# A change to a kernel

A Trainium2 kernel in raw Bass. Each change is traced through the code before it is run; then its result is given, and at the end why.

## The inputs

From the reference program:

~~~python
D_MODEL = 1024
BATCH = 1
SEQ = 1024
DEPTH = 1
N_MIXERS = 2
EPS = 1e-6
GDN_QK_HEADS = 8
GDN_V_HEADS = 16
GDN_HEAD_DIM = 128
GDN_CONV = 4
GDN_CHUNK = 64
GDN_QK_W = GDN_QK_HEADS * GDN_HEAD_DIM
GDN_V_W = GDN_V_HEADS * GDN_HEAD_DIM
GDN_CONV_W = 2 * GDN_QK_W + GDN_V_W
GDN_IN = GDN_CONV_W + GDN_V_W + 2 * GDN_V_HEADS
NSA_HEADS = 16
NSA_GROUPS = 4
NSA_HPG = NSA_HEADS // NSA_GROUPS
NSA_HEAD_DIM = 64
NSA_CMP_LEN = 32
NSA_CMP_STRIDE = 16
NSA_SLC_LEN = 64
NSA_TOP_K = 8
NSA_WINDOW = 512
NSA_QBLOCK = 128
NSA_Q_W = NSA_HEADS * NSA_HEAD_DIM
NSA_KV_W = NSA_GROUPS * NSA_HEAD_DIM
NSA_IN = 2 * NSA_Q_W + 6 * NSA_KV_W + 3 * NSA_HEADS
REL_BUCKETS = 32
REL_MAX_DIST = 128
NEG_INF = -1e30
N_HEADS_A = 4
HEAD_DIM_A = 64
W_A = N_HEADS_A * 2 * HEAD_DIM_A
N_HEADS_B = 4
HEAD_DIM_B = D_MODEL // 8
W_B = N_HEADS_B * HEAD_DIM_B
CONV_W = 4
Q_BLOCK = 128
MLSTM_CHUNK = 64
N_IN = 4 * W_A + 5 * W_B + 2 * N_HEADS_B + 2 * D_MODEL
_drawn_inputs = setup_inputs
def setup_inputs(seed=0):
    out = dict(first_inputs(seed))
    for name, value in second_inputs(seed + 1).items():
        if name != "x":
            out[name + "_2"] = value
    return out
def setup_inputs(seed=0):
    import zlib
    import numpy as np
    out = dict(_drawn_inputs(seed))
    spreads = {}
    factors = {'ada_b': 3.06}
    for name, (base, spread) in spreads.items():
        noise = np.random.default_rng([zlib.crc32(name.encode()), seed]).standard_normal(out[name].shape)
        drawn = base * np.exp(spread * noise) if base else spread * noise
        out[name] = jnp.asarray(drawn.astype(out[name].dtype))
    for name, factor in factors.items():
        out[name] = (out[name] * factor).astype(out[name].dtype)
    return out
~~~

## The kernel

This version passes the check below. Parts that the changes do not touch are left out, as marked.

~~~python
from contextlib import ExitStack
import numpy as np
import concourse.bass as bass
from concourse import mybir
F32 = mybir.dt.float32
F32R = mybir.dt.float32r
ALU = mybir.AluOpType
ACT = mybir.ActivationFunctionType
AX = mybir.AxisListType.X
P = 128
D = 1024
T = 1024
# ... lines 13 to 16 left out
QK_HEADS = 8
V_HEADS = 16
DH = 128
# ... lines 20 to 29 left out
TAPS = 4
# ... lines 31 to 37 left out
def stage_norm(nc, ctx, io, keep):
# ... lines 39 to 41 left out
    with own:
        sem = lambda name: ctx.enter_context(nc.semaphore(name))
# ... lines 44 to 77 left out
        with nc.Block() as block:
# ... lines 79 to 99 left out
            def _(act):
# ... lines 101 to 110 left out
                for i in range(2):
                    nc.scalar.activation(rinv[:, i * HALF:(i + 1) * HALF], ps_ss[i][:], ACT.Ln,
                                         scale=1.0 / D, bias=keep["eps"][:, 0:1]).then_inc(ln_done, 1)
                act.wait_ge(ln_done, 2)
                nc.scalar.activation(rinv[:], rinv[:], ACT.Exp, scale=-0.5).then_inc(rinv_done, 1)
                act.wait_ge(mod_done, 3)
                for k in range(KD):
# ... lines 118 to 120 left out
                    nc.scalar.activation(h[:, k % 3, :], x_sb[:, k, :], ACT.Identity,
                                         scale=gain[:, k:k + 1], bias=mod[:, k:k + 1]).then_inc(h_done, 1)
            @block.tensor
            def _(pe):
# ... lines 125 to 131 left out
                for part, (bank, n) in enumerate(((ps_mod, 2 * KD), (ps_gate, KD))):
                    pe.wait_ge(acc_done, 2 * KD - 1 + part)
                    for m in range(n):
                        at = (2 * KD * part + m) * P
                        last = nc.tensor.matmul(bank[:, m:m + 1], acc[:, at:at + P], keep["ones"][:, 0:1],
                                                start=True, stop=True)
                    last.then_inc(mod_ready, 1)
            @block.vector
            def _(dve):
                def add_up(k):
                    dve.wait_ge(ada_in[k % RING], 16 * (k // RING + 1))
                    for part, cut in enumerate((slice(0, 2 * D), slice(2 * D, 3 * D))):
                        if k == 0:
                            nc.vector.tensor_scalar(acc[:, cut], ada[:, 0, cut], cond[:, 0:1], None, ALU.mult
                                                    ).then_inc(acc_done, 1)
                        else:
                            dve.wait_ge(acc_done, 2 * (k - 1) + part + 1)
                            nc.vector.scalar_tensor_tensor(acc[:, cut], ada[:, k % RING, cut], cond[:, k:k + 1],
                                                           acc[:, cut], ALU.mult, ALU.add).then_inc(acc_done, 1)
                nc.vector.memset(keep["eps"][:], EPS).then_inc(eps_set, 1)
                dve.wait_ge(cond_done, 1)
                add_up(0)
                add_up(1)
                dve.wait_ge(rinv_done, 1)
                for k in range(KD):
                    nc.vector.tensor_tensor(x_sb[:, k, :], x_sb[:, k, :], rinv[:], ALU.mult).then_inc(xn_done, 1)
                for k in range(2, KD):
                    add_up(k)
                dve.wait_ge(mod_ready, 1)
                nc.vector.tensor_tensor(mod[:], ps_mod[:, 0:2 * KD], ada_b[:, 0:2 * KD], ALU.add).then_inc(mod_done, 1)
                dve.wait_ge(mod_done, 1)
                nc.vector.tensor_scalar_add(gain[:], mod[:, KD:2 * KD], 1.0).then_inc(mod_done, 1)
                dve.wait_ge(mod_done, 2)
                nc.vector.tensor_tensor(gain[:], gain[:], g_col[:], ALU.mult).then_inc(mod_done, 1)
                for k in range(KD):
                    dve.wait_ge(h_done, k + 1)
                    nc.vector.tensor_copy(h_hi[:, k, :], h[:, k % 3, :]).then_inc(hi_done, 1)
                    if k % 2:
                        dve.wait_ge(hi_done, k + 1)
                        nc.vector.tensor_tensor(h_lo[:, k, :], h[:, k % 3, :], h_hi[:, k, :].bitcast(F32),
                                                ALU.subtract).then_inc(lo_done[1], 1)
                dve.wait_ge(mod_ready, 2)
                nc.vector.tensor_tensor(keep["gate"][:], ps_gate[:, 0:KD], ada_b[:, 2 * KD:3 * KD], ALU.add
                                        ).then_inc(mod_done, 1)
JOBS = 6
SLOTS = NT + 2
AHEAD = 10
def plan(i):
    jobs = (list(range(4)) if i < QK_HEADS else []) + (list(range(4, JOBS)) if i else [])
    slices = [("slice", j, h, k) for j in jobs for h in range(2) for k in range(KD)]
    out, behind = [], []
    sent = 0
    def finish(s):
        j, h = s[1:3]
        out.append(("evac", j, h))
        if h == 0:
            return
# ... lines 189 to 199 stand in the diff
                behind.append((scale, ("norm",) + w))
    def send(n):
        nonlocal sent, behind
        for _ in range(min(n, len(slices) - sent)):
            s = slices[sent]
            if s[2:] == (0, 1):
                out.append(("split", s[1]))
            elif s[2:] == (0, 2):
                out.append(("weights", s[1]))
            out.append(s)
            sent += 1
            behind = [(n - 1, x) for n, x in behind]
            out.extend(x for n, x in sorted(behind, key=lambda e: e[0]) if n <= 0)
            behind = [(n, x) for n, x in behind if n > 0]
            if s[3] == KD - 1:
                finish(s)
    g = i - 1
    if i == 0:
        send(2 * 2 * KD)
        out.extend([("gcols",), ("bcast", 0), ("edge", 0)])
        for b in range(4):
            for what in ("decay", "dexp"):
                out.append((what, 0, b))
                send(4)
        send(len(slices))
        return out + [x for n, x in sorted(behind, key=lambda e: e[0])]
    if i == 1:
        out.append(("reset", 0))
        send(2)
        out.append(("queries", 0))
        for b in range(4):
            out.extend([("gram", 0, b), ("grammul", 0, b)])
            send(2)
        for b in range(4):
            out.extend([("vcols", 0, b), ("kcols", 0, b), ("vmul", 0, b), ("kmul", 0, b)])
            send(1)
    ahead = i < QK_HEADS
    out.append(("lanes_in",))
    send(AHEAD - sent)
    for q in range(LANE_STEPS):
        out.append(("lane", q))
        send(2)
    out.append(("lanes_out",))
    send(10)
# ... lines 244 to 255 stand in the diff
        send(1)
        out.append(("solve", c))
        if ahead and odd:
            out.append(("gram", i, b))
# ... lines 260 to 275 stand in the diff
    own = ExitStack()
    with own:
        def sb(name, shape, dt=F32):
            return own.enter_context(nc.sbuf_tensor(name, shape, dt))
        def ps(name):
            return own.enter_context(nc.psum_tensor(name, [P, HALF], F32))
        sem = nc.alloc_semaphore
        h_hi, h_lo, ident, ones = keep["h_hi"], keep["h_lo"], keep["ident"], keep["ones"]
        w_raw = sb("w_raw", [P, KD * P])
        w_hi = sb("w_hi", [P, 2, KD * P], F32R)
        w_lo = sb("w_lo", [P, 2, KD * P], F32R)
        pre = sb("pre", [P, 2, TAPS - 1 + T])
        conv_w = sb("conv_w", [P, QK_HEADS, 4, TAPS])
        qv = sb("qv", [P, 3, T])
        kT = sb("kT", [P, 2, T])
        rows = sb("rows", [P, 2, 2, T])
        qd = sb("qd", [P, 2, T])
        gam = sb("gam", [P, SLOTS, 2, P])
        at = sb("at", [P, NT, 2, P])
        vb = sb("vb", [P, NT, 2, P])
        kd = sb("kd", [P, NT, 2, P])
        U = sb("U", [P, NT, 2, P])
        AL = sb("AL", [P, SUB, SUB])
        UL = sb("UL", [P, SUB, SUB])
        lane_tmp = sb("lane_tmp", [P, 64])
        fold = sb("fold", [P, 2 * SUB + 1])
        PF = sb("PF", [P, 2 * NT, BLK])
        TD = sb("TD", [P, 2 * NT, 2 * BLK])
        PM = sb("PM", [P, 2 * NT, 2 * BLK])
        nsq = sb("nsq", [P, HALF])[:]
        nrm = sb("nrm", [P, HALF])[:]
        S = sb("S", [P, 2, P])
        Dl = sb("Dl", [P, 2, P])
        vn = sb("vn", [P, 2, P])
        oT = sb("oT", [P, 2, 2, P])
        tri = sb("tri", [P, P])
        cols = sb("cols", [P, NT, 64])
        eg = sb("eg", [P, NT, V_HEADS])
        nbe = sb("nbe", [P, NT, V_HEADS])
        edl = sb("edl", [P, NT, 2])
        gl = sb("gl", [P, NT, 2])
        adt = sb("adt", [P, 2])
        qbias = sb("qbias", [P, 2])
        p_job = [ps("p_job0"), ps("p_job1")]
        p_mone, p_mtwo, p_turn, p_pre = ps("p_mone"), ps("p_mtwo"), ps("p_turn"), ps("p_pre")
        p_read, p_write = ps("p_read"), ps("p_write")
        grow = vb[:].rearrange("p a b c -> p (a b c)")[:, 0:T]
        gt0 = vb[:].rearrange("p a b c -> p (a b c)")[:, T:2 * T]
        gt1 = kd[:].rearrange("p a b c -> p (a b c)")[:, 0:T]
        N_IT = QK_HEADS + 1
        N_JOBS = 1 + JOBS * QK_HEADS
        plans = [plan(i) for i in range(N_IT)]
        cst = sem("b_cst")
        w_in = sem("b_w_in"); w_hi_done = sem("b_w_hi"); w_lo_done = sem("b_w_lo")
        half_done = sem("b_half"); evac_done = sem("b_evac"); conv_step = sem("b_conv")
        pad_set = sem("b_pad"); silu_done = sem("b_silu")
        nsq_done = sem("b_nsq"); nss_done = sem("b_nss"); nln = sem("b_nln"); nexp = sem("b_nexp"); nmul = sem("b_nmul")
        z_stored = sem("b_zst")
        g_act = sem("b_gact"); g_dve = sem("b_gdve"); g_pe = sem("b_gpe"); g_out = sem("b_gout")
        rows_in = sem("b_rows")
        diff_done = sem("b_diff"); mask_done = sem("b_mask"); decay_done = sem("b_decay"); dbeta_done = sem("b_dbeta")
        edge_dve = sem("b_edged"); edge_act = sem("b_edgea"); gl_done = sem("b_gl"); qexp = sem("b_qexp"); qd_done = sem("b_qd")
        gram_ready = sem("b_gram"); gram_used = sem("b_gramu")
        v_ready = sem("b_vr"); vb_done = sem("b_vb"); k_ready = sem("b_kr"); kd_done = sem("b_kd")
        relayed = sem("b_relay"); lanes_zero = sem("b_lzero"); fold_set = sem("b_fold"); al_in = sem("b_alin"); eye_in = sem("b_eyein"); lane_done = sem("b_lane")
        turned = sem("b_turned"); ul_out = sem("b_ulout"); diag_in = sem("b_diag"); u_zero = sem("b_uzero")
        merge_ready = sem("b_mready"); merge_act = sem("b_mact"); merge_dve = sem("b_mdve")
        read_ready = sem("b_read"); d_done = sem("b_d"); solve_ready = sem("b_solve"); vn_done = sem("b_vn")
        write_ready = sem("b_write"); s_done = sem("b_s"); o_done = sem("b_o")
        o_stored = [sem("b_os0"), sem("b_os1")]
        N_LANE = 2 * (SUB - 1)
        N_DIAG = 16 * 2 * NB
        N_ACT, N_DVE = 9, 8
        Uu = U[:].rearrange("p c a t -> p (c a) t")
        atu = at[:].rearrange("p c a t -> p (c a) t")
        TL = AL
        def job(i, j):
            return JOBS * i - 1 + j - (4 if i == QK_HEADS else 0) if i else 1 + j
        def conv_dst(i, j):
            return (qv[:, 0, :], kT[:, i % 2, :], qv[:, 1, :], qv[:, 2, :])[j]
        def slot(i, c):
            return (NT * i + c) % SLOTS
        def gams(i, b):
            return gam[:, slot(i, 2 * b):slot(i, 2 * b) + 2]
        def before(J):
            return ((J + 1) // JOBS, (J + 1) % JOBS) if J > JOBS - 2 else (0, J - 1)
        def blk(n):
            return slice(n * BLK, (n + 1) * BLK)
        def halves(scratch, q):
            return scratch[:, q * SUB:(q + 1) * SUB, q * SUB:(q + 1) * SUB]
        def lane_rows(q):
            return slice(q * LANES, (q + 1) * LANES)
        def corner(n):
            return blk(1) if n == 1 else blk(0)
        def grid(bank, lo, hi, w, n0, n1):
            return bank[lo:hi, 0:(n1 - n0) * w].rearrange("p (u t) -> p u t", t=w)
        with nc.Block() as block:
            @block.sync
            def _(sp):
                def load(J):
                    if J >= 1:
                        sp.wait_ge(w_lo_done, J)
                    sp.dma_start(w_raw[:], io["w1"][J]).then_inc(w_in, 16)
                load(0)
                for dst, src in ((tri[:], io["tri"]), (conv_w[:], io["conv_w"]),
                                 (adt[32:48, :], io["adt"]), (fold[:], io["fold"])):
                    sp.dma_start(dst, src).then_inc(cst, 16)
                sp.wait_ge(u_zero, 1)
                for lanes in (io["u_lanes"], io["t_lanes"]):
                    sp.dma_start(lanes.rearrange("u s t -> u (s t)"),
                                 U[0:LANES].rearrange("p c a t -> p (c a t)")[:, 0:BLK * BLK]).then_inc(lanes_zero, 16)
                load(1)
                load(2)
                for i in range(N_IT):
                    g = i - 1
                    for s in plans[i]:
                        if s[0] == "weights" and 2 < job(i, s[1]) + 2 < N_JOBS:
                            load(job(i, s[1]) + 2)
                        elif s[0] == "bcast":
                            if i == 0:
                                sp.wait_ge(g_dve, 13)
                                sp.dma_start(io["grows"][0:V_HEADS, :], grow[0:V_HEADS, :]).then_inc(g_out, 16)
                                sp.dma_start(io["grows"][V_HEADS:2 * V_HEADS, :], grow[32:48, :]).then_inc(g_out, 16)
                                sp.wait_ge(g_out, 32)
                            else:
                                sp.wait_ge(dbeta_done, 4 * i)
                                sp.wait_ge(qexp, i)
                                sp.wait_ge(edge_dve, i)
                                sp.wait_ge(gl_done, i)
                            for kind in range(2):
                                for a in range(2):
                                    r = kind * V_HEADS + 2 * i + a
                                    sp.dma_start(rows[:, kind, a, :], io["grows"][r:r + 1, :].broadcast_to([P, T])
                                                 ).then_inc(rows_in, 16)
                        elif s[0] == "grammul":
                            p, b = s[1:]
                            sp.wait_ge(gram_used, 2 * (4 * p + b) + 1)
                            if p >= 1:
                                sp.wait_ge(al_in, 32 * p)
                            for n in range(NB):
                                first = n * 2 * NT + 4 * b
                                sp.dma_start(io["a_lanes"][first:first + 4].rearrange("u s t -> s u t"),
                                             atu[blk(n), 4 * b:4 * b + 4, blk(n)]).then_inc(relayed, 16)
                        elif s[0] == "lanes_in":
                            if g >= 1:
                                sp.wait_ge(ul_out, 64 * g)
                            sp.dma_start(UL[:], io["eye"]).then_inc(eye_in, 16)
                            sp.wait_ge(relayed, 16 * 4 * NB * (g + 1))
                            for q in range(2):
                                sp.dma_start(AL[lane_rows(q)], halves(io["a_lanes"], q)).then_inc(al_in, 16)
                        elif s[0] == "lanes_out":
                            sp.wait_ge(lane_done, N_LANE * (g + 1))
                            if g >= 1:
                                sp.wait_ge(diag_in, N_DIAG * g)
                            else:
                                sp.wait_ge(lanes_zero, 32)
                            for q in range(2):
                                sp.dma_start(halves(io["u_lanes"], q), UL[lane_rows(q)]).then_inc(ul_out, 16)
                            sp.wait_ge(turned, g + 1)
                            for q in range(2):
                                sp.dma_start(halves(io["t_lanes"], q), TL[lane_rows(q)]).then_inc(ul_out, 16)
                        elif s[0] == "diag_in":
                            if g >= 1:
                                sp.wait_ge(solve_ready, NT * g)
                            else:
                                sp.wait_ge(u_zero, 2)
                            sp.wait_ge(ul_out, 64 * (g + 1))
                            for n in range(NB):
                                sp.dma_start(TD[blk(n), :, corner(n)], io["t_lanes"][n * 2 * NT:(n + 1) * 2 * NT].rearrange(
                                    "u t s -> t u s")).then_inc(diag_in, 16)
                            for n in range(NB):
                                sp.dma_start(Uu[blk(n), :, blk(n)], io["u_lanes"][n * 2 * NT:(n + 1) * 2 * NT].rearrange(
                                    "u s t -> s u t")).then_inc(diag_in, 16)
                        elif s[0] == "zstore":
                            J = job(i, s[1])
                            sp.wait_ge(evac_done, 2 * J + 2)
                            sp.dma_start(io["z_scr"][2 * g + s[1] - 4], pre[:, J % 2, TAPS - 1:]).then_inc(z_stored, 16)
                        elif s[0] == "write":
                            g, c = i - 1, s[1]
                            sp.wait_ge(o_done, NT * g + c + 1)
                            sp.dma_start(io["o_scr"][2 * g:2 * g + 2, :, c * P:(c + 1) * P].rearrange("a p t -> p a t"),
                                         oT[:, c % 2]).then_inc(o_stored[c % 2], 16)
                sp.wait_ge(z_stored, 16 * V_HEADS)
                for q in range(2):
                    sp.wait_ge(o_stored[q], 16 * QK_HEADS * NT // 2)
            @block.gpsimd
            def _(pool):
                nc.gpsimd.memset(U[:], 0.0).then_inc(u_zero, 1)
                nc.gpsimd.memset(TD[:], 0.0).then_inc(u_zero, 1)
                pool.wait_ge(cst, 64)
                for i in range(N_IT):
                    g = i - 1
                    for s in plans[i]:
                        if s[0] == "decay":
                            b = s[2]
                            pool.wait_ge(diff_done, 4 * i + b + 1)
                            x = gams(i, b).rearrange("p a b c -> p (a b) c")
                            nc.gpsimd.tensor_tensor(x, x, bc(tri[:], 1, 4), ALU.add).then_inc(mask_done, 1)
                        elif s[0] == "dexp":
                            b = s[2]
                            pool.wait_ge(decay_done, 4 * i + b + 1)
                            if i >= 1:
                                pool.wait_ge(merge_ready, MERGES * g + 5)
                            else:
                                pool.wait_ge(rows_in, 64)
                            for a in range(2):
                                last = nc.gpsimd.tensor_tensor(
                                    at[:, 2 * b:2 * b + 2, a, :], gams(i, b)[:, :, a, :],
                                    rows[:, 0, a, 2 * b * P:(2 * b + 2) * P].rearrange("p (c t) -> p c t", c=2),
                                    ALU.mult)
                                if a == 1:
                                    last.then_inc(dbeta_done, 1)
                        elif s[0] == "queries":
                            pool.wait_ge(qexp, s[1] + 1)
                            pool.wait_ge(nmul, 4 * (s[1] + 1))
                            nc.gpsimd.tensor_tensor(qd[:], qd[:], bc(qv[:, 0, :], 1, 2), ALU.mult).then_inc(qd_done, 1)
            @block.scalar
            def _(act):
                def evac(J, h, func=ACT.Copy):
                    act.wait_ge(half_done, 2 * J + h + 1)
                    nc.scalar.activation(pre[:, J % 2, TAPS - 1 + h * HALF:TAPS - 1 + (h + 1) * HALF], p_job[h][:],
                                         func).then_inc(evac_done, 1)
                act.wait_ge(cst, 64)
                nc.scalar.preload_act_table_set(EXP_LN)
                nc.scalar.activation(adt[32:48, 0:1], adt[32:48, 0:1], ACT.Exp).then_inc(g_act, 1)
                act.wait_ge(pad_set, 5)
                evac(0, 0)
                evac(0, 1)
                act.wait_ge(evac_done, 2)
                nc.scalar.activation(gt0[0:16, :], pre[0:16, 0, TAPS - 1:], ACT.Exp, scale=-1.0).then_inc(g_act, 1)
                nc.scalar.activation(gt0[32:48, :], pre[32:48, 0, TAPS - 1:], ACT.Identity,
                                     bias=adt[32:48, 1:2]).then_inc(g_act, 1)
                act.wait_ge(g_dve, 3)
                nc.scalar.activation(gt1[32:48, :], gt1[32:48, :], ACT.Exp).then_inc(g_act, 1)
                act.wait_ge(g_act, 4)
                nc.scalar.activation(gt1[32:48, :], gt1[32:48, :], ACT.Ln, bias=1.0).then_inc(g_act, 1)
                for i in range(N_IT):
                    g = i - 1
                    for s in plans[i]:
                        if s[0] == "evac":
                            j, h = s[1:]
                            J = job(i, j)
                            if h == 0:
                                if J == 2:
                                    act.wait_ge(g_act, 3)
                                elif J > 2:
                                    it, jt = before(J - 2)
                                    if jt < 4:
                                        act.wait_ge(conv_step, 16 * it + 4 * (jt + 1))
                                    else:
                                        act.wait_ge(z_stored, 16 * (2 * (it - 1) + jt - 3))
                            evac(J, h, ACT.Silu if j >= 4 else ACT.Copy)
                        elif s[0] == "gcols":
                            act.wait_ge(g_pe, 1)
                            nc.scalar.activation(cols[:].rearrange("p a b -> p (a b)"), p_turn[:], ACT.Copy
                                                 ).then_inc(g_act, 1)
                            act.wait_ge(g_act, 6)
                            nc.scalar.activation(eg[:], cols[:, :, 32:48], ACT.Exp).then_inc(g_act, 1)
                        elif s[0] == "tap" and s[2] == 0:
                            j = s[1]
                            dst = conv_dst(i, j)
                            act.wait_ge(evac_done, 2 * job(i, j) + 2)
                            if i >= 1 and j == 0:
                                act.wait_ge(gram_ready, 4 * i)
                                act.wait_ge(qd_done, i)
                            if i >= 1 and j >= 2:
                                act.wait_ge(v_ready, 4 * i)
                            if i >= 2 and j == 1:
                                act.wait_ge(read_ready, NT * (i - 1))
                                act.wait_ge(k_ready, 4 * (i - 1))
                            nc.scalar.activation(dst, pre[:, job(i, j) % 2, 0:T], ACT.Copy, scale=conv_w[:, i, j, 0:1]
                                                 ).then_inc(conv_step, 1)
                        elif s[0] == "silu":
                            j = s[1]
                            act.wait_ge(conv_step, 16 * i + 4 * (j + 1))
                            nc.scalar.activation(conv_dst(i, j), conv_dst(i, j), ACT.Silu).then_inc(silu_done, 1)
                        elif s[0] == "nsquare":
                            w, h = s[1:]
                            m = 4 * i + 2 * w + h
                            src = (qv[:, 0, :] if w == 0 else kT[:, i % 2, :])[:, h * HALF:(h + 1) * HALF]
                            act.wait_ge(silu_done, 4 * i + w + 1)
                            if m >= 1:
                                act.wait_ge(nss_done, m)
                            nc.scalar.activation(nsq, src, ACT.Square).then_inc(nsq_done, 1)
                        elif s[0] == "norm":
                            w, h = s[1:]
                            m = 4 * i + 2 * w + h
                            act.wait_ge(nss_done, m + 1)
                            if m >= 1:
                                act.wait_ge(nmul, m)
                            if m % 2 == 0:
                                nc.scalar.preload_act_table_set(EXP_LN)
                            nc.scalar.activation(nrm, p_pre[:], ACT.Ln, bias=keep["eps"][:, 0:1]).then_inc(nln, 1)
                            act.wait_ge(nln, m + 1)
                            nc.scalar.activation(nrm, nrm, ACT.Exp, scale=-0.5,
                                                 bias=qbias[:, w:w + 1]).then_inc(nexp, 1)
                        elif s[0] == "dexp":
                            b = s[2]
                            act.wait_ge(mask_done, 4 * i + b + 1)
                            x = gams(i, b).rearrange("p a b c -> p (a b c)")
                            nc.scalar.activation(x, x, ACT.Exp).then_inc(decay_done, 1)
                        elif s[0] == "edge":
                            act.wait_ge(edge_dve, s[1] + 1)
                            nc.scalar.activation(edl[:], edl[:], ACT.Exp).then_inc(edge_act, 1)
                        elif s[0] == "reset":
                            p = s[1]
                            if p >= 1:
                                act.wait_ge(s_done, 17 * p)
                            act.wait_ge(rows_in, 64 * (p + 1))
                            nc.scalar.activation(gl[:], rows[:, 1, :, P - 1::P].rearrange("p a c -> p c a"),
                                                 ACT.Exp).then_inc(gl_done, 1)
                        elif s[0] == "queries":
# ... lines 588 to 592 left out
                        elif s[0] == "merge":
# ... lines 594 to 603 left out
                            elif q == 3:
                                nc.scalar.activation(TD[32:64, :, 0:BLK], grid(p_turn, 32, 64, BLK, 0, 16),
                                                     ACT.Copy, scale=-1.0).then_inc(merge_act, 1)
                                nc.scalar.activation(Uu[0:32, :, 32:64], grid(p_turn, 0, 32, BLK, 0, 16),
                                                     ACT.Copy, scale=-1.0).then_inc(merge_act, 1)
# ... lines 609 to 611 left out
                            elif q == 5:
                                nc.scalar.activation(Uu[0:64, 0:8, 64:128], grid(p_turn, 0, 64, 2 * BLK, 0, 8),
                                                     ACT.Copy, scale=-1.0).then_inc(merge_act, 1)
# ... lines 615 to 630 left out
            def _(pe):
# ... lines 632 to 646 left out
                for i in range(N_IT):
                    g = i - 1
                    for s in plans[i]:
# ... lines 650 to 677 left out
                        elif s[0] == "vcols":
# ... lines 679 to 692 left out
                        elif s[0] == "kcols":
# ... lines 694 to 704 left out
                        elif s[0] == "merge":
# ... lines 706 to 729 left out
                            elif q == 2:
                                for u in range(2 * NT):
                                    for r, bank in enumerate((p_mone, p_mtwo)):
# ... lines 733 to 791 left out
            def _(dve):
# ... lines 793 to 800 left out
                for q in range(2):
                    nc.vector.memset(pre[:, q, 0:TAPS - 1], 0.0).then_inc(pad_set, 1)
# ... lines 803 to 829 left out
                for i in range(N_IT):
                    g = i - 1
                    for s in plans[i]:
# ... lines 833 to 838 left out
                        elif s[0] == "tap" and s[2]:
# ... lines 840 to 842 left out
                            nc.vector.scalar_tensor_tensor(dst, pre[:, job(i, j) % 2, q:q + T], conv_w[:, i, j, q:q + 1], dst,
# ... lines 844 to 850 left out
                        elif s[0] == "decay":
# ... lines 852 to 873 left out
                        elif s[0] == "reset":
# ... lines 875 to 879 left out
                        elif s[0] == "grammul":
# ... lines 881 to 888 left out
                        elif s[0] == "vmul":
# ... lines 890 to 899 left out
                        elif s[0] == "kmul":
# ... lines 901 to 987 left out
def stage_out(nc, ctx, io, keep):
    own = ExitStack()
    with own:
        def sb(name, shape, dt=F32):
            return own.enter_context(nc.sbuf_tensor(name, shape, dt))
        sem = nc.alloc_semaphore
        h_hi, h_lo, ones, eps, ident = (keep[n] for n in ("h_hi", "h_lo", "ones", "eps", "ident"))
        y2_hi = sb("y2_hi", [P, V_HEADS - KD, T], F32R)
        y2_lo = sb("y2_lo", [P, V_HEADS - KD, T], F32R)
# ... lines 997 to 1013 left out
        total = ob[:, 1:3, :]
# ... lines 1015 to 1025 left out
        steps = [(q, n) for q in range(len(CH_PASS)) for n in range(V_HEADS)]
        first_ch = [sum(CH_PASS[:q]) for q in range(len(CH_PASS))]
        with nc.Block() as block:
            @block.sync
            def _(sp):
# ... lines 1031 to 1039 left out
                for m in range(len(steps)):
                    if m < V_HEADS:
# ... lines 1042 to 1044 left out
                        sp.dma_start(zb[:, m % 3, :], io["z_scr"][m]).then_inc(oz_in[m % 3], 16)
# ... lines 1046 to 1055 left out
            def _(pool):
                def add_squares(k):
                    for r in range(2):
# ... lines 1059 to 1061 left out
                        if k:
                            nc.gpsimd.tensor_tensor(total[:, r, :], total[:, r, :], sq[:, r, :], ALU.add
                                                    ).then_inc(added, 1)
                for m, (q, n) in enumerate(steps):
# ... lines 1066 to 1082 left out
            def _(act):
                def squares(k):
                    act.wait_ge(bank_used, 2 * (k + 1))
                    for r in range(2):
                        if k >= 2:
                            act.wait_ge(added, 2 * (k - 2) + r + 1)
                        else:
                            act.wait_ge(ylo_done, V_HEADS)
                            act.wait_ge(ss_done, V_HEADS)
                        dst = sq[:, r, :] if k else total[:, r, :]
                        nc.scalar.activation(dst, x1[:, k, :], ACT.Square,
                                             scale=(fg[:, k:k + 1] if r else 1.0)).then_inc(sq2, 1)
                nc.scalar.preload_act_table_set(EXP_LN)
                for n in range(V_HEADS + 1):
                    if n < V_HEADS:
# ... lines 1098 to 1101 left out
                    if n >= 1:
# ... lines 1103 to 1106 left out
                        for i in range(2):
                            nc.scalar.activation(rinv[:, i * HALF:(i + 1) * HALF], p_ss[i][:], ACT.Ln,
                                                 scale=1.0 / DH, bias=eps[:, 0:1]).then_inc(ln_done, 1)
                        act.wait_ge(ln_done, 2 * m + 2)
                        nc.scalar.activation(rinv[:], rinv[:], ACT.Exp, scale=-0.5).then_inc(rinv_done, 1)
                for k in range(KD):
                    squares(k)
                act.wait_ge(y_done, V_HEADS)
                act.wait_ge(ss2, 2)
                for i in range(2):
                    nc.scalar.activation(rinv[:, i * HALF:(i + 1) * HALF], p_ss[i][:], ACT.Ln, scale=1.0 / D,
                                         bias=eps[:, 0:1]).then_inc(ln2, 1)
                act.wait_ge(ln2, 2)
                nc.scalar.activation(rinv[:], rinv[:], ACT.Exp, scale=-0.5).then_inc(ri2, 1)
# ... lines 1121 to 1123 left out
                nc.scalar.activation(rin2, rin2, ACT.Exp, scale=-0.5).then_inc(ri2, 1)
# ... lines 1125 to 1132 left out
            def _(pe):
# ... lines 1134 to 1142 left out
                for m, (q, n) in enumerate(steps):
                    if q == 0 and n + 1 < V_HEADS:
# ... lines 1145 to 1147 left out
                    for c in range(CH_PASS[q]):
                        hi, lo = w_hi[:, m % 2, c * P:(c + 1) * P], w_lo[:, m % 2, c * P:(c + 1) * P]
                        for i in range(2):
# ... lines 1151 to 1156 left out
                            last = nc.tensor.matmul(bank[:], lo, y(0, n)[:, cut], start=False,
                                                    stop=(n == V_HEADS - 1))
                    last.then_inc(w_used, 1)
                for r, bank in enumerate((p_ss, p_s2)):
                    pe.wait_ge(added, 2 * (KD - 1) - 1 + r)
                    pe.wait_ge(ln_done, 2 * V_HEADS) if r == 0 else pe.wait_ge(bank_used, 2 * first_ch[2])
                    for i in range(2):
                        last = nc.tensor.matmul(bank[i][:], ones[:], total[:, r, i * HALF:(i + 1) * HALF],
# ... lines 1165 to 1173 left out
            def _(dve):
                def drain(q):
                    dve.wait_ge(w_used, V_HEADS * (q + 1))
# ... lines 1177 to 1198 left out
                for m, (q, n) in enumerate(steps):
# ... lines 1200 to 1225 left out
                dve.wait_ge(ylo_done, V_HEADS)
# ... lines 1227 to 1235 left out
def mix_plan(projects, recurs):
# ... lines 1237 to 1261 left out
    total = sum(weight(s) for s in steps)
    out, sent, passed = [], 0, 0
    def send(upto):
        nonlocal sent
        while sent < min(upto, len(slices)):
            s = slices[sent]
            if s[2:] == (0, 2):
                out.append(("weights", s[1]))
            out.append(s)
            sent += 1
            if s[3] == KD - 1:
                out.append(("evac", s[1], s[2]))
                if s[2] == 1:
                    if MIX_JOBS[s[1]] in ("qb", "kb"):
                        out.append(("conv", s[1] - 3))
                    if MIX_JOBS[s[1]] in ("za", "ob", "zb"):
                        out.append(("gstore", s[1] - 6))
                    if MIX_JOBS[s[1]] == "vb":
                        out.append(("silu",))
    if not recurs:
        send(4 * KD)
        out.append(("gcols",))
    for s in steps:
        out.append(s)
        if weight(s):
            passed += weight(s)
            send(passed * len(slices) // total)
    send(len(slices))
    return out
def stage_mix(nc, ctx, io, keep):
    own = ExitStack()
    with own:
# ... lines 1294 to 1297 left out
        sem = lambda name: ctx.enter_context(nc.semaphore(name))
# ... lines 1299 to 1303 left out
        pre = sb("m_pre", [P, TAPS - 1 + T])
        conv_w = sb("m_conv_w", [P, HB, 2, TAPS])
# ... lines 1306 to 1371 left out
        with nc.Block() as block:
            @block.sync
            def _(sp):
# ... lines 1375 to 1386 left out
                sp.dma_start(r_i[0:4, :], pre[32:36, TAPS - 1:]).then_inc(i_moved, 16)
# ... lines 1388 to 1437 left out
            def _(act):
                def evac(J, h, out, func=ACT.Copy, scale=1.0):
                    act.wait_ge(half_done, 2 * J + h + 1)
                    nc.scalar.activation(out[:, h * HALF:(h + 1) * HALF], p_job[h][:], func,
                                         scale=scale).then_inc(evac_done, 1)
                nc.scalar.preload_act_table_set(EXP_LN)
                evac(0, 0, pre[:, TAPS - 1:])
                evac(0, 1, pre[:, TAPS - 1:])
# ... lines 1446 to 1451 left out
                for i in range(N_IT):
                    g = i - 1
                    o, n = order[i]
                    for s in plans[i]:
                        if s[0] == "evac":
# ... lines 1457 to 1471 left out
                            elif name in ("qb", "kb"):
# ... lines 1473 to 1478 left out
                                evac(J, h, pre[:, TAPS - 1:])
# ... lines 1480 to 1483 left out
                        elif s[0] == "gcols":
# ... lines 1485 to 1487 left out
                            nc.scalar.activation(cols[:, 1], p_t[:, 32:64].rearrange("p (t h) -> p t h", h=HB),
                                                 ACT.Exp, scale=-1.0).then_inc(g_act, 1)
                        elif s[0] == "silu":
# ... lines 1491 to 1507 left out
                        elif s[0] == "score":
# ... lines 1509 to 1514 left out
                            nc.scalar.activation(sc[:, t % 2, c, 0:w], sc[:, t % 2, c, 0:w], ACT.Exp, scale=-1.0,
                                                 bias=mn[:, t % 2, c:c + 1], accum_out=ls[:, t % 2, c:c + 1]
                                                 ).then_inc(exp_done, 1)
                        elif s[0] == "blend":
# ... lines 1519 to 1522 left out
                            nc.scalar.activation(sc[:, t % 2, 1, 0:w], sc[:, t % 2, 1, 0:w], ACT.Copy,
                                                 scale=r1[:, t % 2:t % 2 + 1]).then_inc(p1_done, 1)
                        elif s[0] == "cols":
# ... lines 1526 to 1539 left out
                            else:
                                act.wait_ge(edge_act, 2 * g + 1)
                                for t in range(4):
                                    last = nc.scalar.activation(kw[:, 4 * h + t, :], p_t[:, t * P:(t + 1) * P], ACT.Copy,
                                                                scale=wk[:, 4 * h + t:4 * h + t + 1])
# ... lines 1545 to 1554 left out
                        elif s[0] == "update":
# ... lines 1556 to 1560 left out
                            nc.scalar.activation(hb[:], p_u[:, 0:P], ACT.Copy, scale=den[:, 1:2]).then_inc(hb_done, 1)
# ... lines 1562 to 1681 left out
            def _(dve):
# ... lines 1683 to 1687 left out
                nc.vector.memset(pre[:, 0:TAPS - 1], 0.0).then_inc(set_up, 1)
# ... lines 1689 to 1699 left out
                nc.vector.tensor_scalar(r_lf[0:4, :], pre[0:4, TAPS - 1:], bif[0:4, 0:1], None, ALU.add
# ... lines 1701 to 1731 left out
                for i in range(N_IT):
                    g = i - 1
                    o, n = order[i]
                    for s in plans[i]:
                        if s[0] == "weights" and 2 < job(i, s[1]) + 1 < N_JOBS:
                            split_hi(job(i, s[1]) + 1)
                        elif s[0] == "conv":
# ... lines 1739 to 1744 left out
                            nc.vector.tensor_scalar(dst, pre[:, 0:T], conv_w[:, i, j, 0:1], None,
                                                    ALU.mult).then_inc(conv_step, 1)
                            for q in range(1, TAPS):
                                dve.wait_ge(conv_step, base + q)
                                nc.vector.scalar_tensor_tensor(dst, pre[:, q:q + T], conv_w[:, i, j, q:q + 1], dst,
# ... lines 1750 to 1768 left out
                        elif s[0] == "score":
# ... lines 1770 to 1779 left out
                            nc.vector.tensor_tensor_reduce(
                                out=sc[:, t % 2, c, 0:w], in0=p_sc[:, 0:w], in1=alibi[:, T - w:], scale=1.0,
# ... lines 1782 to 1837 left out
def stage_merge(nc, ctx, io, keep):
    own = ExitStack()
    with own:
# ... lines 1841 to 1844 left out
        sem = lambda name: ctx.enter_context(nc.semaphore(name))
# ... lines 1846 to 1873 left out
        at = {job: J for J, job in enumerate(MERGE_JOBS)}
# ... lines 1875 to 1880 left out
        with nc.Block() as block:
# ... lines 1882 to 1954 left out
            def _(act):
                def square(n):
# ... lines 1957 to 1975 left out
                square(0)
                for n in range(NY):
# ... lines 1978 to 1981 left out
                    for i in range(2):
                        nc.scalar.activation(rinv[:, i * HALF:(i + 1) * HALF], p_ss[i][:], ACT.Ln, scale=1.0 / P,
                                             bias=eps[:, 0:1]).then_inc(ln_done, 1)
                    act.wait_ge(ln_done, 2 * n + 2)
                    nc.scalar.activation(rinv[:], rinv[:], ACT.Exp, scale=-0.5).then_inc(ri_done, 1)
                    if n + 1 < NY:
                        square(n + 1)
# ... lines 1989 to 2005 left out
                for t in range(NT):
# ... lines 2007 to 2016 left out
                    nc.scalar.activation(rr[:, 0:1], rr[:, 0:1], ACT.Ln, scale=1.0 / D, bias=eps[:, 0:1]).then_inc(r_ln, 1)
                    act.wait_ge(r_ln, 2 * t + 1)
                    nc.scalar.activation(rr[:, 0:1], rr[:, 0:1], ACT.Exp, scale=-0.5).then_inc(r_ln, 1)
            @block.tensor
            def _(pe):
# ... lines 2022 to 2034 left out
                for J, (what, c) in enumerate(MERGE_JOBS):
# ... lines 2036 to 2177 left out
def _tiles(w, starts, width=P):
    k = w.shape[0] // P
    out = []
    for cols in starts:
        pieces, at = [], 0
        for place, first, n in cols:
            if place > at:
                pieces.append(np.zeros((w.shape[0], place - at), w.dtype))
            pieces.append(w[:, first:first + n])
            at = place + n
        if at < width:
            pieces.append(np.zeros((w.shape[0], width - at), w.dtype))
        t = np.concatenate(pieces, axis=1)
        out.append(t.reshape(k, P, width).transpose(1, 0, 2).reshape(P, k * width))
# ... lines 2192 to 2208 left out
def _layout(inputs):
    a = {k: np.asarray(v) for k, v in inputs.items()}
    qk, vw = QK_HEADS * DH, V_HEADS * DH
    first = [[(0, 2 * qk + 2 * vw, 16), (32, 2 * qk + 2 * vw + 16, 16)]]
    conv = []
    for g in range(QK_HEADS + 1):
        if g < QK_HEADS:
            own = [g * P, qk + g * P, 2 * qk + 2 * g * P, 2 * qk + (2 * g + 1) * P]
            conv.append(own)
# ... lines 2218 to 2280 left out
SCRATCH = {
    "grows": (2 * V_HEADS, T),
# ... lines 2283 to 2285 left out
    "z_scr": (V_HEADS, P, T),
    "o_scr": (V_HEADS, P, T),
# ... lines 2288 to 2297 left out
    io = {}
    for name, a in arrays.items():
        io[name] = nc.dram_tensor("in_" + name, a.shape, F32, kind="ExternalInput").ap()
    for name, shape in SCRATCH.items():
        io[name] = nc.dram_tensor(name, shape, F32, kind="Internal").ap()
# ... lines 2303 to 2306 left out
~~~

## The check

Each version is built for the chip and then run in the instruction-level simulator with its race detector on. The run must end, and the outputs must be finite and agree with the reference within bounds. A version can fail by a data race, a semaphore race, a deadlock, NaN or inf, wrong values, a read of memory that it has not written, or a refusal by the build. The simulator fills memory that was never written with NaN and refuses most reads of bytes that still belong to an earlier tile. The race detector takes semaphore waits and drains, with what follows from them, as order. Queue order serves between TensorE's matmuls and transposes, except in the row-tile case below; on another engine it does not order a compute instruction's write after an earlier compute instruction's read, whatever the distance. It also counts as data races, when nothing orders them, two engines on one PSUM bank and 32-partition quadrant, reads included; two matmuls from different row tiles of one tiling mode into one bank and quadrant; and two Pool instructions in which different Q7 cores both read or both write the same 16 partitions, the cores being counted from each operand's start partition. A wait on an engine's compute instruction covers its earlier compute instructions. Most reads of SBUF or PSUM bytes last written under another tensor's name are refused, padding included.

## Change 1, to the kernel above

~~~diff
--- before.py
+++ after.py
@@ -189,11 +189,11 @@
         if j < 4:
             for q in range(TAPS):
                 behind.append((1 + q, ("tap", j, q)))
-            behind.append((15, ("silu", j)))
+            behind.append((10, ("silu", j)))
         if j >= 4:
             out.append(("zstore", j))
         if j == 1:
-            for m, (square, total, scale) in enumerate(((1, 5, 6), (7, 11, 14), (20, 30, 31), (32, 36, 38))):
+            for m, (square, total, scale) in enumerate(((1, 5, 6), (7, 11, 12), (13, 17, 18), (19, 23, 24))):
                 w = (m // 2, m % 2)
                 behind.append((square, ("nsquare",) + w))
                 behind.append((total, ("nsum",) + w))
@@ -244,12 +244,12 @@
     if ahead:
         out.append(("bcast", i))
     out.append(("diag_in",))
-    send(72 - sent)
+    send(52 - sent)
     if ahead:
         out.append(("decay", i, 0))
     for q in range(MERGES):
         out.append(("merge", q))
-        send(2)
+        send(3)
     for c in range(NT):
         b, odd = c // 2, c % 2
         out.append(("read", c))
@@ -260,16 +260,18 @@
             if b:
                 out.append(("kmul", i, b - 1))
         elif ahead and c:
-            out.extend([("kcols", i, b - 1), ("decay", i, b)])
+            out.extend([("kcols", i, b - 1), ("vcols", i, b - 1), ("decay", i, b)])
+        else:
+            send(1)
         out.append(("write", c))
         if ahead and odd:
-            out.extend([("grammul", i, b), ("vcols", i, b)])
+            out.append(("grammul", i, b))
         elif ahead:
             out.append(("vmul", i, b - 1) if b else ("edge", i))
             out.append(("dexp", i, b))
-        send(1)
+        send(2)
     if ahead:
-        out.extend([("kcols", i, 3), ("reset", i), ("vmul", i, 3), ("kmul", i, 3), ("queries", i)])
+        out.extend([("kcols", i, 3), ("vcols", i, 3), ("reset", i), ("vmul", i, 3), ("kmul", i, 3), ("queries", i)])
     send(len(slices))
     return out + [x for n, x in sorted(behind, key=lambda e: e[0])]
 def stage_deltanet(nc, ctx, io, keep):
~~~

### Trace

1. The diff, hunk by hunk.
 - `finish`: `silu` lag goes from 15 to 10 slices after a job ends. It touches `qv`, `kT`, `silu_done`.
 - `finish`: the `nsquare`/`nsum`/`norm` lags become (1,5,6), (7,11,12), (13,17,18), (19,23,24). They touch `nsq`, `nrm`, `p_pre`, `nsq_done`, `nss_done`, `nln`, `nexp`, `nmul`.
 - Before `diag_in`'s successors: `send(72 - sent)` becomes `send(52 - sent)`, and each merge sends 3 slices, not 2.
 - Chunk loop: `vcols(i, b-1)` moves from after `grammul` at odd c to after `kcols` at the next even c. A `send(1)` is added in the else branch, and the closing send is 2.
 - Tail: `("vcols", i, 3)` now follows `("kcols", i, 3)`.
 No buffer, shape or semaphore count changes; only positions in the lists that every queue walks.

2. All queues walk the same `plans[i]`. A wait can form a cycle only if its producer now stands later in the list than its consumer. So each moved event has to be checked against its producers.

3. Slice arithmetic for 1 <= i < 8. `slices` has 6 jobs * 16 = 96 entries, and job j ends at 16(j+1). An item with lag n is emitted once n further slices have been sent. The taps of job j land at 16(j+1)+1 to +4 and its `silu` at +10: slices 26, 42, 58, 74 for j = 0..3. `silu` waits `conv_step, 16 * i + 4 * (j + 1)`, whose last increment is the tap at +4. The producer is earlier. The next job's first tap is at +17, so the count cannot be met by another job's taps.

4. Norm chain, counted from 32. Squares fall at 33, 39, 45, 51; sums at 37, 43, 49, 55; norms at 38, 44, 50, 56. `nsquare` waits `silu_done, 4 * i + w + 1`. For w = 0 it needs the silu at 26, before 33. For w = 1 it needs the silu at 42, before 45. Lag 13 would have been too early under the old silu position 47, but silu moved as well. Closed.

5. Is `nsq` or `nrm` overwritten too soon at the tighter spacing? `nsquare` m waits `nss_done, m`; sum m-1 stands at least 2 slices earlier. `norm` m waits `nss_done, m + 1` and `nmul, m`; norm m-1 is earlier, and its DVE half belongs to the same event. Square m+1 still follows norm m, as before (7 > 6, 13 > 12, 19 > 18). The guards are counts, not distances. The PE guard on `p_pre` is in omitted lines; norm m still precedes sum m+1 in the list.

6. ScalarE table sets: silu(1) at 42 now sits between norm 0 (38, with the preload) and norm 1 (44, without one). Could Ln or Exp then run under the wrong set? The Trainium skill's ScalarE page says a back-end pass puts a load before every activation that needs one, so the preload is not the sole protection. The old list also had this shape: norm 2 and silu(2) both at 63, stable sort giving norm 2 first, then norm 3 at 70 without a preload. The cost is switches, not values.

7. Position at the merges. Odd or even i >= 2: `send(AHEAD - sent)`, the lane sends, `send(10)`, then up to 52. `LANE_STEPS` is not printed, but 52 is the floor. For i = 1 the first blocks send 2 + 8 + 4 = 14, and `send(AHEAD - sent)` is `send(-4)`, an empty range. Any negative argument at `send(52 - sent)` is equally empty. `MERGES` is not printed, yet branch `q == 5` exists, so at least six merges. The total after them is at least 52 + 18 = 70.

8. Chunk loop from 70. c = 0: `send(1)`, else-branch `send(1)`, closing `send(2)`: 74. c = 1: `send(1)`: 75, then `gram(i, 0)`, which needs the normalised q and k, ready from 56. The end of c = 1 gives 77. c = 2: `send(1)` gives 78, then `kcols(i, 0)` and `vcols(i, 0)`. `vcols` needs the silu of jobs 2 and 3, at 58 and 74. Four slices of margin remain. With the old lag 15, silu(3) would be at 79 and this would be a cycle; with lag 10 it closes.

9. Middle and last chunks: c = 7 ends near 95, and `send(len(slices))` sends the rest. Job 4 ends at 80 and job 5 at 96; their `zstore` follows their evac. An evac waiting for `z_stored` looks two jobs back, to an earlier entry.

10. Reuse of `qv`: taps with j >= 2 wait `v_ready, 4 * i`. Before iteration i, `vcols` has run for p = 0..i-1, which is 4i increments; for i = 1 the four `vcols(0, b)` lie before slice 15. The last one, now in the tail of iteration i-1, still precedes the tap at 49. Tap j = 0 waits `gram_ready, 4 * i` and `qd_done, i`, with producers likewise earlier.

11. Does swapping `kcols` and `vcols` put a PSUM use on top of another? The i = 1 preamble issues `vcols`, `kcols`, `vmul`, `kmul`. If the two shared a bank, `kcols` would have to wait for a later `vmul`; so they are likely in separate banks, or parts that need no such wait. Old steady order: grammul b, vcols b, kcols b, vmul b, gram b+1, kmul b. New: grammul b, kcols b, vcols b, vmul b, gram b+1, kmul b. The vcols-to-vmul span only shrinks, and the kcols-to-kmul span keeps its place. A wait that `kcols` borrowed from `vcols` would show here, but both PE bodies are left out.

12. Norm 3 and its sum (55, 56) now fall between merges. The printed merge lines use `p_mone`, `p_mtwo` and `p_turn`, while the norm reads `p_pre`. The DVE product goes to `kT[:, i % 2, :]`, while g = i-1 works in the other half. No overlap is visible.

13. i = 0: all 64 slices are sent before `gcols`, so the norms end at 56. Job 3's taps and silu stay in `behind` and are returned sorted, taps (1..4) before silu (10). `vcols(0, ·)` in plan 1 comes after them. i = 8: jobs 4 and 5 only, no `behind`; extra sends are capped by `len(slices) - sent`.

14. Weighing: every printed wait keeps its producer earlier in the list. The riskiest new access is `vcols(i, 0)` at slice 78 reading the values finished by silu(3) at 74; `behind.append((10, ("silu", j)))` closes it. The remaining doubt is a hidden wait in `kcols` that leaned on `vcols`, or a hidden use of `p_pre` in a merge. The forecast is a pass.

Verdict before the run: it passes the check (chance of passing: 86 in 100).

### Result

The version failed with a semaphore race.

~~~text
SemaphoreRace: SP (I-954) increments semaphore 142:b_zst from 224 to 240 and is not ordered after Activation (I-2472)'s wait for it >= 224, which can be met by SP (I-947) (incremented it to 224) and also by this update: on hardware the wait may pass after either.
~~~

## Trying a fix

`z_stored` gains 16 per `zstore`. I-947 is the 14th store, job (7,5), 208 to 224; I-954 is the 15th, job (8,4), 224 to 240. I-2472 is ScalarE's wait for 224 before it evacuates job 48. I-954 waits only for the evacuation of job 47, which precedes I-2472, so its early engine increments can fill the count for late ones of I-947.

Likely, store 14 formerly preceded the last `grammul` DMAs, whose `relayed` wait in `lanes_in` covered it. With `send(52 - sent)` and the new sends, job (7,5) ends in the tail, after those DMAs; exactly seven SP instructions then lead to I-954.

The repair must order each store after its predecessor's completion. A wait at the issuing line does so for every pair and leaves the new schedule alone.

~~~diff
--- before.py
+++ after.py
@@ -452,4 +452,6 @@
                             J = job(i, s[1])
                             sp.wait_ge(evac_done, 2 * J + 2)
+                            if 2 * g + s[1] > 4:
+                                sp.wait_ge(z_stored, 16 * (2 * g + s[1] - 4))
                             sp.dma_start(io["z_scr"][2 * g + s[1] - 4], pre[:, J % 2, TAPS - 1:]).then_inc(z_stored, 16)
                         elif s[0] == "write":
~~~

Store n, counted from 0, now waits for 16n, so I-954 starts only after the full 224 and cannot stand in for I-947. The new waits count only stores already issued on SP, so they close no cycle, and the next increment follows each wait. The first store skips it. Buffers and totals stay the same. What remains is a later fault in the last iteration or a value error that this stop hid. Chance of passing: 88 in 100.

The patched version passed the check.

The run confirms that `sp.wait_ge(z_stored, 16 * (2 * g + s[1] - 4))` removes the race and adds no cycle; it does not test the account of the older order, and the patched version was not run on a chip. The patch cures the fault and keeps the whole change. It gives up overlap between consecutive `zstore` DMAs and holds SP's later instructions at each of those waits; a wait before job 47's store alone would meet this message, so the repair did not have to order each store after its predecessor's completion.

## Why change 1 failed

An increment outside a wait's count that could otherwise fill the count for a counted one is safe only when ordered after the wait or after the increments that it counted. Before the change the second held: with at least 84 slices sent before the chunks, slice 96 fell by c = 5, so the relays of `grammul(7, 3)`, waited for in plan 8, came later on SP's queue. Most likely that wait also covered job 46's store; the runs do not test this.

The Trainium skill's DMA page says completion is not FIFO per issuing engine, and that two DMAs in flight on one semaphore can satisfy a count early. On a chip evac 48 could therefore overwrite bytes still being stored.

The trace in hindsight. Step 9 stopped short at "An evac waiting for `z_stored` looks two jobs back, to an earlier entry." That sentence holds, but the step tested for deadlock only and assumed that an earlier producer makes a count unambiguous. Step 2 had framed the trace that way. Only step 3 asked whether another increment could meet a wait, and only for `conv_step`.

Step 9 already had c = 7 ending near 95, which puts the last `zstore` of plan 7 in the tail. Putting i = 8 through `before(J - 2)` gives job 48 a wait on job 46's store. The next store, job 47's, is reached at slice 16 of plan 8, after `send(AHEAD - sent)` and three lane steps. Only the eye and lane loads stand between the two stores on the queue, and nothing printed in the failing version makes the later store wait for them.

Step 14 then rested the pass on "every printed wait keeps its producer earlier in the list", which does not answer a semaphore race. Step 13 was also false, though not the cause: plan 0 calls `send(2 * 2 * KD)`, which is 32 slices at 16 per job, before `gcols`; the other 32 follow in the `send(4)` calls.

To carry over. When a reschedule moves an increment of a shared counting semaphore, or an instruction that may order one, take each wait's value and find the increments beyond it; each that could otherwise fill the count for a counted one must be ordered after the wait, or after the increments that the wait counted. Include the last iteration, where the job list is shorter.
